# A change to a kernel

A Trainium2 kernel in raw Bass. Each change is traced through the code before it is run; then its result is given, and at the end why.

## The inputs

From the reference program:

~~~python
D_MODEL = 1024
BATCH = 1
SEQ = 2048
DEPTH = 1
DEC_BATCH = 1
DEC_SEQ = 64
PAST_LEN = 128
CHUNK = 64
CONV_CH = 512
CONV_WIDTH = 31
N_HEADS = 8
HEAD_DIM = 64
ATTN_W = N_HEADS * HEAD_DIM
MIX_W = CONV_CH + ATTN_W
IN_COLS = 2 * CONV_CH + 3 * ATTN_W
D_FF = 4 * D_MODEL
Q_BLOCK = 128
EPS = 1e-6
kernel_name = "hymba_conformer_stickbreaking_stream_step"
_drawn_inputs = setup_inputs
def setup_inputs(seed: int = 0) -> dict:
    key = jax.random.key(seed)
    ks = jax.random.split(key, 20)
    f32 = jnp.float32
    def nrm(k, shape, scale):
        return jax.random.normal(k, shape, f32) * scale
    return {
        "x_prompt": nrm(ks[0], (BATCH, SEQ, D_MODEL), 1.0),
        "x_sample": nrm(ks[1], (DEC_BATCH, DEC_SEQ, D_MODEL), 1.0),
        "cache_k": nrm(ks[2], (DEPTH, DEC_BATCH, PAST_LEN, N_HEADS, HEAD_DIM), 1.0),
        "cache_v": nrm(ks[3], (DEPTH, DEC_BATCH, PAST_LEN, N_HEADS, HEAD_DIM), 1.0),
        "state_conv": nrm(ks[4], (DEPTH, DEC_BATCH, CONV_WIDTH - 1, CONV_CH), 0.5),
        "g_mix": 1.0 + nrm(ks[5], (DEPTH, D_MODEL), 0.02),
        "w_in": nrm(ks[6], (DEPTH, D_MODEL, IN_COLS), D_MODEL ** -0.5),
        "w_dw": nrm(ks[7], (DEPTH, CONV_WIDTH, CONV_CH), CONV_WIDTH ** -0.5),
        "b_dw": nrm(ks[8], (DEPTH, CONV_CH), 0.02),
        "g_cn": 1.0 + nrm(ks[9], (DEPTH, CONV_CH), 0.02),
        "b_cn": nrm(ks[10], (DEPTH, CONV_CH), 0.02),
        "w_pw": nrm(ks[11], (DEPTH, CONV_CH, CONV_CH), CONV_CH ** -0.5),
        "g_q": 1.0 + nrm(ks[12], (DEPTH, HEAD_DIM), 0.02),
        "g_k": 1.0 + nrm(ks[13], (DEPTH, HEAD_DIM), 0.02),
        "w_out": nrm(ks[14], (DEPTH, MIX_W, D_MODEL), MIX_W ** -0.5),
        "g_ff": 1.0 + nrm(ks[15], (DEPTH, D_MODEL), 0.02),
        "w_ff1": nrm(ks[16], (DEPTH, D_MODEL, D_FF), D_MODEL ** -0.5),
        "w_ff2": nrm(ks[17], (DEPTH, D_FF, D_MODEL), D_FF ** -0.5),
    }
def setup_inputs(seed=0):
    import zlib
    import numpy as np
    out = dict(_drawn_inputs(seed))
    spreads = {}
    factors = {'b_dw': 3.84, 'g_cn': 6.157, 'b_cn': 6.816, 'g_q': 37.504, 'g_k': 7.89, 'g_ff': 3.448}
    for name, (base, spread) in spreads.items():
        noise = np.random.default_rng([zlib.crc32(name.encode()), seed]).standard_normal(out[name].shape)
        drawn = base * np.exp(spread * noise) if base else spread * noise
        out[name] = __import__('jax').numpy.asarray(drawn.astype(out[name].dtype))
    for name, factor in factors.items():
        out[name] = (out[name] * factor).astype(out[name].dtype)
    return out
~~~

## The kernel

This version passes the check below. Parts that the changes do not touch are left out, as marked.

~~~python
import concourse.bass as bass
from concourse import mybir
from collections import namedtuple
from contextlib import ExitStack
F32 = mybir.dt.float32
F32R = mybir.dt.float32r
ALU = mybir.AluOpType
ACT = mybir.ActivationFunctionType
AX = mybir.AxisListType
P = 128
D = 1024
KD = D // P
SEQ, DEC, PAST = 2048, 64, 128
NH, HD = 8, 64
AW = NH * HD
CC, CW = 512, 31
CB = CC // P
HIST = CW - 1
# ... lines 19 to 21 left out
CHUNK = 512
NC = SEQ // CHUNK
TMAX = CHUNK + DEC
SLAB = 1024
RAW = 4
RING = 8
GROUPS = 24
G_AG, G_K, G_V, G_Q, G_PW, G_OUT, G_FF = 0, 2, 3, 4, 5, 6, 8
# ... lines 30 to 36 stand in the diff
def splits(c):
    return [(0, TMAX // 2), (TMAX // 2, TMAX // 2)] if c == NC - 1 else [(0, CHUNK)]
def conv_pieces(c):
    return [(0, 0, CHUNK)] + ([(SMP, CHUNK, DEC)] if c == NC - 1 else [])
def passes(c):
    prompt = [[(P * i, P, CHUNK * c + P * (i + 1)) for i in (2 * p, 2 * p + 1)] for p in range(2)]
# ... lines 43 to 46 left out
Piece = namedtuple("Piece", "head p t q0 r a0 n diag last ends m x tg v ob")
def key_groups(a, n):
    blocks = [((a + x) // P, min(P, n - x)) for x in range(0, n, P)]
    return [blocks[x:x + 4] for x in range(0, len(blocks), 4)]
def round_heads(kind):
    return NH if kind else 2
def att_sequence(kind, pairs):
    seq, m, x, tg, v = [], 0, 0, 0, 0
    for head in range(round_heads(kind)):
        for p, pair in enumerate(pairs):
            parts = [(SLAB, 2 * SLAB), (0, SLAB)] if pair[0][2] > SLAB else [(0, SLAB)]
            for part, (a, b) in enumerate(parts):
                for t, (q0, r, keys) in enumerate(pair):
                    n = min(keys, b) - a
                    diag, last, ends = part == 0, part == len(parts) - 1, t == len(pair) - 1
# ... lines 62 to 67 left out
def behind(k, delay, pieces, first):
    j = k - delay
    if j < 0:
        return None if first else (-1, j + pieces)
    return (0, j) if j < pieces else None
def build(nc, x_prompt, x_sample, cache_k, cache_v, state_conv, g_mix, w_in, w_dw, b_dw, g_cn, b_cn, w_pw,
# ... lines 74 to 76 left out
    with ctx:
        base = (nc.sbuf_base + 31) // 32 * 32
        at = [base]
        def place(name, shape, dt=F32, offset=None):
            n = 4
            for s in shape[1:]:
                n *= s
            if offset is None:
                offset = at[0]
                at[0] += (n + 31) // 32 * 32
            return nc.alloc_sbuf_tensor_at(name, shape, dt, offset=offset)
# ... lines 88 to 90 left out
        w_hi = [place(f"w_hi{g}", [P, 4, SLAB], F32R, o_w + g * half) for g in range(2)]
        w_lo = [place(f"w_lo{g}", [P, 4, SLAB], F32R, o_w + g * half + half // 2) for g in range(2)]
        o_raw = at[0]
        w_raw = place("w_raw", [P, RAW, SLAB])
        resid = place("resid", [P, 5, D])
        o_h = at[0]
        hT_hi = place("hT_hi", [P, KD, TMAX], F32R)
        hT_lo = place("hT_lo", [P, KD, TMAX], F32R)
        o_mix = at[0]
        mixT_hi = place("mixT_hi", [P, KD, TMAX], F32R)
        mixT_lo = place("mixT_lo", [P, KD, TMAX], F32R)
        uT = place("uT", [P, CB, SMP + HIST + DEC])
        o_cv = at[0]
        cacc = place("cacc", [P, CB, CVW])
# ... lines 105 to 110 stand in the diff
        gk = place("gk", [P, HD])
        ident = place("ident", [P, P])
        ones = place("ones", [P, P])
        neghalf = place("neghalf", [P, 1])
        ssum = place("ssum", [P, 5])
# ... lines 116 to 123 stand in the diff
        raw_kq = place("raw_kq", [P, 2, AW], offset=o_t)
        sqr = place("sqr", [P, AW], offset=o_t + 4096)
        kn = place("kn", [P, 2, AW], offset=o_t + 6144)
        packed = place("packed", [P, 2, NH, P], F32R, o_t + 10240)
        vout = place("vout", [P, 2, AW], offset=o_ch)
# ... lines 129 to 137 left out
        cvout = place("cvout", [HIST, 2, CC], offset=o_t + 12288)
        hid_hi = place("hid_hi", [P, 4, TMAX], F32R, o_cv)
        hid_lo = place("hid_lo", [P, 4, TMAX], F32R, o_cv + 4 * TMAX * 4)
        frel = place("frel", [P, 2, BANK], offset=o_mix)
        fsq = place("fsq", [P, 2, BANK], offset=o_mix + 4096)
        KB, VB, QB = SEQ * 4, (SEQ // P) * P * 4, 2 * CHUNK * 4
# ... lines 144 to 151 stand in the diff
        of = place("of", [P, 2 * P], offset=o_cv + 4 * SLAB * 4 + 1024)
        crow = place("crow", [CW + 3, CC], offset=o_t)
        srow = place("srow", [HIST, CC], offset=o_t + 2048)
        ps = ctx.enter_context(nc.psum_tensor("ps", [P, 8, BANK], F32))
        k_d = nc.dram_tensor("k_scratch", [NH, P, SEQ], F32).ap()
# ... lines 157 to 160 left out
        def sem(name):
            return ctx.enter_context(nc.semaphore(name))
        raw_in = [sem(f"raw_in{j}") for j in range(RAW)]
        hi_done, lo_done = sem("hi_done"), sem("lo_done")
        consts, rows_in, vec_t, vec_ok, ch_start, gains_in = (sem(n) for n in (
            "consts", "rows_in", "vec_t", "vec_ok", "ch_start", "gains_in"))
        ck_in, cv_in, ck_hi, ck_lo, cv_hi, cv_lo, ckT_ps, ckT_ok, cache_out = (sem(n) for n in (
            "ck_in", "cv_in", "ck_hi", "ck_lo", "cv_hi", "cv_lo", "ckT_ps", "ckT_ok", "cache_out"))
        x_in = [sem(f"x_in{i}") for i in range(5)]
        grow_in, n_ss, n_var, n_rstd, n_xn, n_tp, n_hi, n_lo = (sem(n) for n in (
            "grow_in", "n_ss", "n_var", "n_rstd", "n_xn", "n_tp", "n_hi", "n_lo"))
        ag_ps, ag_sig, ag_u, hist_ok, taps = (sem(n) for n in ("ag_ps", "ag_sig", "ag_u", "hist_ok", "taps"))
        kvq_ps, kvq_cp, kq_sq, kq_ss, kq_var, kq_rs, kq_mul, kq_n, pk_hi, pk_lo, v_lo, kqT_ps, kqT_ok = (sem(n) for n in (
            "kvq_ps", "kvq_cp", "kq_sq", "kq_ss", "kq_var", "kq_rs", "kq_mul", "kq_n", "pk_hi", "pk_lo", "v_lo",
            "kqT_ps", "kqT_ok"))
        kn_out = [sem(f"kn_out{i}") for i in range(2)]
        vo_out = [sem(f"vo_out{i}") for i in range(2)]
        vp_out, kT_out, qT_out = sem("vp_out"), sem("kT_out"), sem("qT_out")
        sd_ok, nwt = sem("sd_ok"), sem("nwt")
        mean_ps, xc_ok, sq_ok, var_ps, var_ok, lnr_ok, yn_ok, sg_ok, cm_ok, c_hi, c_lo, cvo_ps, cvo_ok, cvo_out = (
            sem(n) for n in ("mean_ps", "xc_ok", "sq_ok", "var_ps", "var_ok", "lnr_ok", "yn_ok", "sg_ok", "cm_ok",
# ... lines 182 to 201 stand in the diff
                        return before, n
                    for key in before:
                        before[key] += n[key] * NH // round_heads(k)
            return before, None
        def att_counter(c, kind):
            before, cn = att_counts(c, kind)
            def cnt(what, n, it, rel):
                return it * cn[what] + (before[what] + rel * cn[what] + n)
            return cnt
        def turned(q):
            return q.tg + len(key_groups(q.a0, q.n))
        def aT_blocks(q, grp):
            return [(b - q.a0 // P + KD * (q.v % 2), w) for b, w in grp]
# ... lines 215 to 222 left out
        def evacuate(copy, sub, dst, grp, t, r, bank, done):
            w0 = grp[0][1]
            b0, n = grp[0][0], len(grp)
            same = [x for x in grp if x[1] == w0]
            parts = [(b0, len(same), w0, 0)]
            if len(same) < n:
                parts.append((b0 + len(same), 1, grp[-1][1], len(same)))
            for q, (b, m, w, k0) in enumerate(parts):
                o = dst[0:w, b:b + m, t * P:t * P + r]
                i = bank[0:w, k0 * r:(k0 + m) * r].rearrange("p (a b) -> p a b", a=m)
                ins = copy(o, i) if sub is None else copy(o, i, sub[0:w, b:b + m, t * P:t * P + r].bitcast(F32), ALU.subtract)
                if q == len(parts) - 1:
                    ins.then_inc(done, 1)
        def bank(k, r, x0, x1):
            return ps[0:r, 2 * (k % 2):2 * (k % 2) + 2, :].rearrange("p a b -> p (a b)")[:, x0:x1]
        block = ctx.enter_context(nc.Block())
        def att_outputs(c):
            kind = passes(c)[-1][0]
            before, n = att_counts(c, kind)
            return before["o"] + n["o"] * NH // round_heads(kind)
        @block.sync
        def _(sp):
            def load_slab(slab, src, width=None):
                j = slab % RAW
                if not isinstance(slab, int) or slab >= RAW:
                    sp.wait_ge(lo_done, slab - RAW + 1)
# ... lines 249 to 251 left out
                sp.dma_start(dst, src).then_inc(raw_in[j], 16)
# ... lines 253 to 257 left out
            def load_group(c, g):
                if c >= NC:
                    return
                for j in range(4):
                    slab = 4 * (GROUPS * c + g) + j
                    if g < G_K:
                        col = (j % 2) * CC + (2 * g + j // 2) * P
                        src = w_in_k[:, :, col:col + P]
                    elif g <= G_Q:
                        col = 2 * CC + {G_K: 1, G_V: 2, G_Q: 0}[g] * AW
                        src = w_in_k[:, 2 * j:2 * j + 2, col:col + AW]
                    elif g == G_PW:
                        src = w_pw_k[:, j, :]
# ... lines 271 to 278 stand in the diff
                    col = 4 * e + j
                    sl = bass.ts(col, P)
                    n = 4 * (GROUPS * c + G_FF) + 8 * e + j
                    sp.wait_ge(lo_done, n - RAW + 1)
                    sp.dma_start(w_raw[:, j, :].rearrange("p (a b) -> p a b", a=KD),
                                 w1_k[:, :, sl]).then_inc(raw_in[j], 16)
            def load_ff2(c, e):
                for j in range(4):
                    n = 4 * (GROUPS * c + G_FF + 1) + 8 * e + j
                    sp.wait_ge(lo_done, n - RAW + 1)
# ... lines 289 to 303 left out
            for c in range(NC):
# ... lines 305 to 307 left out
                for i, (q0, r) in enumerate(tl):
                    if c and i < 4:
                        sp.wait_ge(y_out[i], 16 * c)
                    src = x_prompt[0, t0 + q0:t0 + q0 + r, :] if i < 4 else x_sample[0]
                    sp.dma_start(resid[0:r, i, :], src).then_inc(x_in[i], 16)
# ... lines 313 to 362 left out
                for kind, pairs in passes(c):
                    cnt = att_counter(c, kind)
                    before, n = att_counts(c, kind)
                    def load_head(it, b):
                        h = 2 * it + b
                        k_b, v_b, q_b, done = a_k[b], a_v[b], a_q[b], at_in[b]
                        nk = CHUNK * (c + 1)
                        sp.dma_start(k_b[:, 0:nk].bitcast(F32), k_d[h, :, 0:nk]).then_inc(done, 16)
                        sp.dma_start(q_b[:, 0, :].bitcast(F32), q_d[h, :, t0:t0 + CHUNK]).then_inc(done, 16)
                        for p0 in (0, HD):
                            sp.dma_start(q_b[p0:p0 + HD, 1, :].bitcast(F32),
                                         q_d[h, HD - p0:P - p0, t0:t0 + CHUNK]).then_inc(done, 16)
                        sp.dma_start(v_b[:, 0:nk // P, :].bitcast(F32), v_d[h, :, 0:nk // P, :]).then_inc(done, 16)
                    def load_running():
                        done = at_in[0]
                        sp.dma_start(a_k[0][:, 0:NH * (PAST + DEC)].bitcast(F32).rearrange("p (h k) -> p h k", h=NH),
                                     ks_d.rearrange("h p k -> p h k")).then_inc(done, 16)
                        qv = [a_q[0][:, v, :].bitcast(F32).rearrange("p (h k) -> p h k", h=NH) for v in range(2)]
                        sp.dma_start(qv[0], q_d[:, :, SEQ:SEQ + DEC].rearrange("h p k -> p h k")).then_inc(done, 16)
                        for p0 in (0, HD):
                            sp.dma_start(qv[1][p0:p0 + HD],
                                         q_d[:, HD - p0:P - p0, SEQ:SEQ + DEC].rearrange("h p k -> p h k")).then_inc(done, 16)
                        for b, rows in ((0, P), (1, DEC)):
                            sp.dma_start(a_v[0][0:rows, b:2 * NH:2, :].bitcast(F32),
                                         vs_d[:, 0:rows, b, :].rearrange("h p k -> p h k")).then_inc(done, 16)
                    if kind == 0:
                        sp.wait_ge(o_lo, before["o"] + 1)
                        for b in range(2):
                            load_head(0, b)
                        with sp.Fori(1, NH // 2) as it:
                            for b in range(2):
                                sp.wait_ge(v_ps, cnt("v", (b + 1) * (n["v"] // 2), it, -1))
                                load_head(it, b)
                        slot0_free = cnt("v", n["v"] // 2, NH // 2 - 1, 0)
# ... lines 397 to 404 stand in the diff
                    load_ff1(c, e + 1)
                load_ff2(c, FFE - 1)
                load_group(c + 1, 0)
                load_group(c + 1, 1)
                for i, (q0, r) in enumerate(tl):
# ... lines 410 to 421 left out
        def _(pool):
            def split_lo(c, g, j, width=SLAB):
                n = 4 * (GROUPS * c + g) + j
                pool.wait_ge(hi_done, n + 1)
                nc.gpsimd.tensor_tensor(w_lo[g % 2][:, j, 0:width], w_raw[:, j, 0:width],
                                        w_hi[g % 2][:, j, 0:width].bitcast(F32), ALU.subtract).then_inc(lo_done, 1)
# ... lines 428 to 433 left out
            def norm(c, which):
                nb = norm_base(c, which)
                for i, (q0, r) in enumerate(tiles(c)):
# ... lines 437 to 439 left out
                    nc.gpsimd.tensor_scalar(rstd[0:r, i:i + 1], ssum[0:r, i:i + 1], 1.0 / D, EPS,
                                            ALU.mult, ALU.add).then_inc(n_var, 1)
                    pool.wait_ge(n_var, nb + i + 1)
                    nc.gpsimd.tensor_tensor(rstd[0:r, i:i + 1], rstd[0:r, i:i + 1], neghalf[0:r, :],
                                            ALU.pow).then_inc(n_rstd, 1)
            nc.gpsimd.memset(ident[:], 0.0).then_inc(consts, 1)
            nc.gpsimd.memset(ones[:], 1.0).then_inc(consts, 1)
            nc.gpsimd.memset(neghalf[:], -0.5).then_inc(consts, 1)
# ... lines 448 to 456 stand in the diff
                if c == 0:
                    split_lo_group(0, 0)
                norm(c, 0)
                split_lo_group(c, 1)
                split_lo_group(c, 2)
                kq0 = 8 * c
                for s, (sec, i, m) in enumerate(kvq_events(c)):
                    if m is not None:
# ... lines 465 to 467 left out
                        nc.gpsimd.tensor_scalar(hrs[0:rr, m % 2, :], hss[0:rr, m % 2, :], 1.0 / HD, EPS,
                                                ALU.mult, ALU.add).then_inc(kq_var, 1)
                        pool.wait_ge(kq_var, u + 1)
                        nc.gpsimd.tensor_tensor(hrs[0:rr, m % 2, :], hrs[0:rr, m % 2, :],
                                                neghalf[0:rr, :].to_broadcast([rr, NH]), ALU.pow).then_inc(kq_rs, 1)
                    if i < 4:
# ... lines 474 to 496 stand in the diff
                        with pool.Fori(1, rounds) as it:
                            steps(it, range(L))
                    steps(rounds - 1, range(L, L + 1))
                split_lo_group(c, G_OUT + 1)
                split_lo_group(c, G_FF)
                norm(c, 1)
                with pool.Fori(0, FFE - 1) as e:
                    for g in (G_FF + 1, G_FF + 2):
                        for j in range(4):
                            n = 4 * (GROUPS * c + g) + 8 * e + j
                            pool.wait_ge(hi_done, n + 1)
                            nc.gpsimd.tensor_tensor(w_lo[g % 2][:, j, :], w_raw[:, j, :],
                                                    w_hi[g % 2][:, j, :].bitcast(F32), ALU.subtract).then_inc(lo_done, 1)
# ... lines 510 to 512 left out
        def _(act):
            def split_hi(c, g, j, width=SLAB, e=None):
                act.wait_ge(raw_in[j], 16 * (GROUPS * c + g + 1) + (32 * e if e is not None else 0))
                nc.scalar.copy(w_hi[g % 2][:, j, 0:width], w_raw[:, j, 0:width]).then_inc(hi_done, 1)
# ... lines 517 to 558 left out
            for c in range(NC):
# ... lines 560 to 585 left out
                for s in range(len(evs) + 3):
                    if s < len(evs):
# ... lines 588 to 590 left out
                        src = ps[0:r, 4 + s % 4, :]
# ... lines 592 to 631 left out
                if c == NC - 1:
                    for q in range(2):
                        act.wait_ge(cvo_ps, q + 1)
                        nc.scalar.copy(cvout[:, q, :], ps[0:HIST, 4 + q, :]).then_inc(cvo_ok, 1)
                for n, (a, q0, w) in enumerate(conv_pieces(c)):
# ... lines 637 to 648 left out
                    for k in range(CB):
# ... lines 650 to 652 left out
                        nc.scalar.activation(csig[:, k % 2, 0:w], cacc[:, k, a:a + w], ACT.Sigmoid,
                                             bias=vecs[:, k, CW + 2:CW + 3], scale=vecs[:, k, CW + 1:CW + 2]).then_inc(sg_ok, 1)
                        nc.scalar.activation(cid[:, k % 2, 0:w], cacc[:, k, a:a + w], ACT.Identity,
                                             bias=vecs[:, k, CW + 2:CW + 3], scale=vecs[:, k, CW + 1:CW + 2]).then_inc(sg_ok, 1)
# ... lines 657 to 659 left out
                        nc.scalar.copy(cT_hi[:, k, a:a + w], cacc[:, k, a:a + w]).then_inc(c_hi, 1)
                split_hi_group(c, G_OUT)
                act.wait_ge(qT_out, 16 * (c + 1))
                for m in range(CB):
                    for n, (a, q0, w) in enumerate(conv_pieces(c)):
                        npc = len(conv_pieces(c))
# ... lines 666 to 698 stand in the diff
                            w = sum(x[1] for x in pairs[q.p])
                            act.wait_ge(v_ps, cnt("v", q.v + 1, it, rel))
                            act.wait_ge(o_lo, cnt("o", q.ob + 1, it, rel))
                            mine = q.head % 2 * HD
                            nc.scalar.copy(osb[mine:mine + HD, 0:w],
                                           ps[HD - mine:P - mine, 6 + q.ob % 2, 0:w]).then_inc(o_cp, 1)
# ... lines 705 to 713 stand in the diff
                    rounds = NH // round_heads(kind)
                    steps(0, range(L), first=True)
                    if rounds > 1:
                        with act.Fori(1, rounds) as it:
                            steps(it, range(L))
                    steps(rounds - 1, range(L, L + 4))
                split_hi_group(c, G_OUT + 1)
# ... lines 721 to 725 left out
                def hi_of(e, k):
                    j, s = k // ns, k % ns
                    s0, w = sp_[s]
                    act.wait_ge(f_sq, f1b + k + 1 + e * 4 * ns)
                    nc.scalar.copy(hid_hi[:, j, s0:s0 + w], fsq[:, k % 2, 0:w]).then_inc(f_hi, 1)
# ... lines 731 to 752 left out
        def _(dve):
            def norm(c, which):
# ... lines 755 to 758 left out
                for i in range(len(tl) + 1):
                    if i < len(tl):
# ... lines 761 to 764 left out
                        nc.vector.scalar_tensor_tensor(out=xn[0:r, i % 2, :], in0=resid[0:r, i, :],
                                                       scalar=rstd[0:r, i:i + 1], in1=g_row[0:r, :],
                                                       op0=ALU.mult, op1=ALU.mult).then_inc(n_xn, 1)
                    if i >= 1:
                        q0, r = tl[i - 1]
                        for hf in range(2):
                            dve.wait_ge(n_hi, 2 * (nb + i - 1) + hf + 1)
                            nc.vector.tensor_tensor(hT_lo[:, 4 * hf:4 * hf + 4, q0:q0 + r],
                                                    ps[:, 4 + hf, 0:4 * r].rearrange("p (a b) -> p a b", a=4),
                                                    hT_hi[:, 4 * hf:4 * hf + 4, q0:q0 + r].bitcast(F32),
# ... lines 775 to 782 stand in the diff
            dve.wait_ge(cv_hi, 1)
            nc.vector.tensor_tensor(vpack[:, :, HD:P], vout[:, 0, :].rearrange("p (h d) -> p h d", h=NH),
                                    vpack[:, :, 0:HD].bitcast(F32), ALU.subtract).then_inc(cv_lo, 1)
            for c in range(NC):
                tl = tiles(c)
# ... lines 788 to 791 left out
                if c:
                    dve.wait_ge(taps, TAPS * c)
                    nc.vector.tensor_copy(uT[:, :, 0:HIST], uT[:, :, CHUNK:CHUNK + HIST]).then_inc(hist_ok, 1)
                dve.wait_ge(hist_ok, 2 + c)
# ... lines 796 to 870 left out
                for n, (a, q0, w) in enumerate(conv_pieces(c)):
# ... lines 872 to 888 left out
                    nc.vector.tensor_tensor(ntmp[:, 0:w], ntmp[:, 0:w], lnv[:, 0:w], ALU.mult).then_inc(nwt, 1)
                    dve.wait_ge(nwt, 3 * lb + 3)
                    nc.vector.scalar_tensor_tensor(out=lnr[:, 0:w], in0=ntmp[:, 0:w], scalar=1.5, in1=lnr[:, 0:w],
                                                   op0=ALU.add, op1=ALU.mult).then_inc(lnr_ok, 1)
                    dve.wait_ge(lnr_ok, lb + 1)
                    dve.wait_ge(xc_ok, CB * (lb + 1))
                    for k in range(CB):
                        nc.vector.tensor_tensor(cacc[:, k, a:a + w], cacc[:, k, a:a + w], lnr[:, 0:w],
                                                ALU.mult).then_inc(yn_ok, 1)
                    for k in range(CB + 1):
                        if k < CB:
                            dve.wait_ge(sg_ok, 2 * (CB * lb + k + 1))
                            nc.vector.tensor_tensor(cacc[:, k, a:a + w], csig[:, k % 2, 0:w], cid[:, k % 2, 0:w],
                                                    ALU.mult).then_inc(cm_ok, 1)
                        if k >= 1:
                            dve.wait_ge(c_hi, CB * lb + k)
                            nc.vector.tensor_tensor(cT_lo[:, k - 1, a:a + w], cacc[:, k - 1, a:a + w],
                                                    cT_hi[:, k - 1, a:a + w].bitcast(F32), ALU.subtract).then_inc(c_lo, 1)
                npc = len(conv_pieces(c))
                for m in range(CB):
                    for n, (a, q0, w) in enumerate(conv_pieces(c)):
                        ev = CB * c + npc * m + n
                        dve.wait_ge(pw_hi, ev + 1)
                        nc.vector.tensor_tensor(mixT_lo[:, m, q0:q0 + w], ps[:, (ev - CB * c) % 4, 0:w],
                                                mixT_hi[:, m, q0:q0 + w].bitcast(F32), ALU.subtract).then_inc(pw_lo, 1)
                dve.wait_ge(consts, 6)
                if c == NC - 1:
                    dve.wait_ge(cvo_out, 32)
                for kind, pairs in passes(c):
                    cnt = att_counter(c, kind)
                    seq = att_sequence(kind, pairs)
                    L = len(seq)
                    def mask(k, it):
                        q = seq[k]
# ... lines 923 to 965 stand in the diff
                            w = sum(x[1] for x in pairs[q.p])
                            col = CHUNK if kind else pairs[q.p][0][0]
                            me = slice(q.head % 2 * HD, q.head % 2 * HD + HD)
                            blk = CB + q.head // 2 if kind else it + (CB + rel)
                            dst = mixT_hi[me, blk, col:col + w]
                            o = q.ob + 1
                            dve.wait_ge(o_cp, cnt("o", o, it, rel))
                            nc.vector.tensor_tensor(of[me, 0:w], ps[me, 6 + q.ob % 2, 0:w], osb[me, 0:w], ALU.add).then_inc(o_sum, 1)
                            dve.wait_ge(o_sum, cnt("o", o, it, rel))
                            nc.vector.tensor_copy(dst, of[me, 0:w]).then_inc(o_hi, 1)
                            dve.wait_ge(o_hi, cnt("o", o, it, rel))
                            nc.vector.tensor_tensor(mixT_lo[me, blk, col:col + w], of[me, 0:w], dst.bitcast(F32),
                                                    ALU.subtract).then_inc(o_lo, 1)
                    def steps(it, ks, first=False):
                        for k in ks:
# ... lines 981 to 989 stand in the diff
                    steps(0, range(L), first=True)
                    if rounds > 1:
                        with dve.Fori(1, rounds) as it:
                            steps(it, range(L))
                    steps(rounds - 1, range(L, L + 4))
                for hf in range(2):
                    for i, (q0, r) in enumerate(tl):
                        ev = hf * nt + i
                        dve.wait_ge(out_ps, 8 * c + ev + 1)
                        v = resid[0:r, i, hf * BANK:(hf + 1) * BANK]
                        nc.vector.tensor_tensor(v, ps[0:r, 4 + ev % 4, :], v, ALU.add).then_inc(out_add, 1)
# ... lines 1001 to 1003 left out
                def round_(e):
                    for k in range(4 * ns + 1):
                        if k < 4 * ns:
# ... lines 1007 to 1010 left out
                            nc.vector.tensor_tensor(fsq[:, k % 2, 0:w], frel[:, k % 2, 0:w], frel[:, k % 2, 0:w],
                                                    ALU.mult).then_inc(f_sq, 1)
                        if k >= 1:
                            j, s = (k - 1) // ns, (k - 1) % ns
                            s0, w = sp_[s]
                            dve.wait_ge(f_hi, f1b + k + e * 4 * ns)
                            nc.vector.tensor_tensor(hid_lo[:, j, s0:s0 + w], fsq[:, (k - 1) % 2, 0:w],
                                                    hid_hi[:, j, s0:s0 + w].bitcast(F32), ALU.subtract).then_inc(f_lo, 1)
                    for ev in range(2 * nt):
                        i, hf = ev // 2, ev % 2
# ... lines 1021 to 1027 left out
        def _(pe):
# ... lines 1029 to 1065 left out
            for c in range(NC):
# ... lines 1067 to 1077 left out
                for g in range(2):
                    for j in range(4):
# ... lines 1080 to 1082 left out
                        for s, (s0, w) in enumerate(sp_):
                            ev = (4 * g + j) * ns + s
                            old = ev - 4
# ... lines 1086 to 1162 left out
                for kind, pairs in passes(c):
                    cnt = att_counter(c, kind)
                    seq = att_sequence(kind, pairs)
                    L = len(seq)
                    loads = 16 * 5
                    loaded = loads * (NH // 2) * (c + kind)
                    def scores(k, it, first):
                        q = seq[k]
                        slot, q0, k0 = (0, q.head * DEC, q.head * (PAST + DEC)) if kind else (q.head, q.q0, q.a0)
# ... lines 1172 to 1178 stand in the diff
                                ins = nc.tensor.matmul(ps[0:q.r, 2 * (k % 2) + x // BANK, 0:w], a_q[slot][:, v, q0:q0 + q.r],
                                                       a_k[slot][:, k0 + x:k0 + x + w], start=v == 0, stop=v == 1)
# ... lines 1181 to 1197 stand in the diff
                        if not q.ends:
                            return
                        pair = pairs[q.p]
                        slot, v0 = (0, q.head * 2) if kind else (q.head, 0)
                        pe.wait_ge(t_lo, cnt("t", turned(q), it, rel))
                        if q.diag:
                            back = -1 if not first or q.ob else 0
                            pe.wait_ge(o_lo, cnt("o", q.ob + 1 + back, it, rel))
                        blocks = [b for grp in key_groups(q.a0, q.n) for b in grp]
                        width = sum(x[1] for x in pair)
                        for blk, w in blocks:
                            c0 = P * sum(x[2] <= blk * P for x in pair)
                            (own, _w), = aT_blocks(q, [(blk, w)])
                            for v, src in enumerate((aT_hi, aT_lo)):
# ... lines 1212 to 1214 left out
                        ins.then_inc(v_ps, 1)
# ... lines 1216 to 1229 left out
                pe.wait_ge(o_lo, att_outputs(c) + 1)
# ... lines 1231 to 1248 left out
                with pe.Fori(0, FFE) as e:
# ... lines 1250 to 1262 left out
                    for ev in range(2 * nt):
                        i, hf = ev // 2, ev % 2
# ... lines 1265 to 1297 left out
~~~

## The check

Each version is built for the chip and then run in the instruction-level simulator with its race detector on. The run must end, and the outputs must be finite and agree with the reference within bounds. A version can fail by a data race, a semaphore race, a deadlock, NaN or inf, wrong values, a read of memory that it has not written, or a refusal by the build. The simulator fills memory that was never written with NaN and refuses most reads of bytes that still belong to an earlier tile.

## Change 1, to the kernel above

~~~diff
--- before.py
+++ after.py
@@ -30,7 +30,7 @@
 FFE = FF // P // 4
 SMP = CHUNK + HIST
 CVW = SMP + DEC
-ACT_TABLE_LN_EXP = 6
+NO_LIMIT, EXCLUDED = 3e38, -1e4
 def tiles(c):
     t = [(P * i, P) for i in range(CHUNK // P)]
     return t + [(CHUNK, DEC)] if c == NC - 1 else t
@@ -105,6 +105,7 @@
         cT_lo = place("cT_lo", [P, CB, CVW], F32R, o_cv)
         o_ch = at[0]
         cT_hi = place("cT_hi", [P, CB, CVW], F32R)
+        o_grow = at[0]
         g_row = place("g_row", [P, D])
         vecs = place("vecs", [P, CB, CW + 3])
         gq = place("gq", [P, HD])
@@ -116,8 +117,7 @@
         rstd = place("rstd", [P, 5])
         hss = place("hss", [P, 2, NH])
         hrs = place("hrs", [P, 2, NH])
-        carry = place("carry", [P, 2])
-        past = place("past", [P, P])
+        limit = place("limit", [P, P])
         xn = place("xn", [P, 2, D], offset=o_cv)
         kqT = place("kqT", [P, NH, TMAX], F32R, o_mix)
         o_t = o_mix + NH * TMAX * 4
@@ -144,8 +144,9 @@
         a_k = [place(f"a_k{b}", [P, SEQ], F32R, o_h + b * KB) for b in range(2)]
         a_v = [place(f"a_v{b}", [P, SEQ // P, P], F32R, o_h + 2 * KB + b * VB) for b in range(2)]
         a_q = [place("a_q0", [P, 2, CHUNK], F32R, o_h + 2 * KB + 2 * VB),
-               place("a_q1", [P, 2, CHUNK], F32R, o_cv + 3 * SLAB * 4)]
-        sc = [place(f"sc{i}", [P, SLAB], F32, o_cv + i * SLAB * 4 if i < 3 else o_raw + 3 * SLAB * 4) for i in range(4)]
+               place("a_q1", [P, 2, CHUNK], F32R, o_grow)]
+        beta = [place(f"beta{i}", [P, SLAB], F32, o_raw + i * SLAB * 4) for i in range(4)]
+        stay = [place(f"stay{i}", [P, SLAB], F32, o_cv + i * SLAB * 4) for i in range(4)]
         aT_hi = place("aT_hi", [P, SEQ // P, 2 * P], F32R, o_w + half)
         aT_lo = place("aT_lo", [P, SEQ // P, 2 * P], F32R, o_w + half + half // 2)
         osb = place("osb", [P, 2 * P], offset=o_cv + 4 * SLAB * 4)
@@ -182,20 +183,19 @@
                              "c_hi", "c_lo", "cvo_ps", "cvo_ok", "cvo_out"))
         pw_ps, pw_hi, pw_lo, out_ps, out_add = (sem(n) for n in ("pw_ps", "pw_hi", "pw_lo", "out_ps", "out_add"))
         at_in = [sem(f"at_in{b}") for b in range(2)]
-        z_ps, z_msk, z_abs, s_exp, s_ln, s_lnm, s_p, s_fin, s_edge, s_scan, s_a, s_am, t_ps, t_hi, t_lo, v_ps, o_cp, o_sum, o_hi, o_lo = (
-            sem(n) for n in ("z_ps", "z_msk", "z_abs", "s_exp", "s_ln", "s_lnm", "s_p", "s_fin", "s_edge", "s_scan", "s_a",
-                             "s_am", "t_ps", "t_hi", "t_lo", "v_ps", "o_cp", "o_sum", "o_hi", "o_lo"))
+        z_ps, z_msk, s_sg, s_scan, s_a, t_ps, t_hi, t_lo, v_ps, o_cp, o_sum, o_hi, o_lo = (
+            sem(n) for n in ("z_ps", "z_msk", "s_sg", "s_scan", "s_a", "t_ps", "t_hi", "t_lo", "v_ps", "o_cp", "o_sum", "o_hi", "o_lo"))
         f1_ps, f_rel, f_sq, f_hi, f_lo, f2_ps, f2_add = (sem(n) for n in (
             "f1_ps", "f_rel", "f_sq", "f_hi", "f_lo", "f2_ps", "f2_add"))
         y_out = [sem(f"y_out{i}") for i in range(5)]
         def norm_base(c, which):
             return 2 * 4 * c + which * len(tiles(c))
         def att_counts(c, kind):
-            before = dict(z=0, m=0, e=0, x=0, t=0, v=0, o=0)
+            before = dict(z=0, m=0, x=0, t=0, v=0, o=0)
             for cc in range(NC):
                 for k, pairs in passes(cc):
                     seq = att_sequence(k, pairs)
-                    n = dict(z=len(seq), m=sum(q.diag for q in seq), e=sum(not q.diag for q in seq),
+                    n = dict(z=len(seq), m=sum(q.diag for q in seq),
                              x=sum(not q.last for q in seq), t=sum(len(key_groups(q.a0, q.n)) for q in seq),
                              v=sum(q.ends for q in seq), o=seq[-1].ob + 1)
                     if (cc, k) == (c, kind):
@@ -271,8 +271,6 @@
                     elif g < G_FF:
                         hf = g - G_OUT
                         src = w_out_k[:, 2 * j:2 * j + 2, hf * BANK:(hf + 1) * BANK]
-                        if hf == 1 and j == RAW - 1:
-                            sp.wait_ge(o_lo, att_outputs(c) + 1)
                     load_slab(slab, src, CC if g == G_PW else None)
             def load_ff1(c, e):
                 for j in range(4):
@@ -397,8 +395,9 @@
                     else:
                         sp.wait_ge(v_ps, slot0_free)
                         load_running()
+                sp.wait_ge(o_lo, att_outputs(c) + 1)
+                load_group(c, G_OUT + 1)
                 load_gain(c, 1)
-                load_group(c, G_OUT + 1)
                 load_ff1(c, 0)
                 with sp.Fori(0, FFE - 1) as e:
                     load_ff2(c, e)
@@ -448,9 +447,9 @@
             pool.wait_ge(consts, 3)
             nc.gpsimd.affine_select(out=ident[:], in_=ident[:], compare_op=ALU.not_equal, fill=1.0, base=0,
                                     pattern=[[-1, P]], channel_multiplier=1).then_inc(consts, 1)
-            nc.gpsimd.memset(past[:], 1.0).then_inc(consts, 1)
+            nc.gpsimd.memset(limit[:], NO_LIMIT).then_inc(consts, 1)
             pool.wait_ge(consts, 5)
-            nc.gpsimd.affine_select(out=past[:], in_=past[:], compare_op=ALU.is_gt, fill=0.0, base=0,
+            nc.gpsimd.affine_select(out=limit[:], in_=limit[:], compare_op=ALU.is_gt, fill=EXCLUDED, base=0,
                                     pattern=[[-1, P]], channel_multiplier=1).then_inc(consts, 1)
             for c in range(NC):
                 nt = len(tiles(c))
@@ -474,23 +473,20 @@
                         g = {"k": G_V, "v": G_Q, "q": G_PW}[sec]
                         split_lo(c, g, i, CC if g == G_PW else SLAB)
                 split_lo_group(c, G_OUT)
-                pool.wait_ge(consts, 6)
                 for kind, pairs in passes(c):
                     cnt = att_counter(c, kind)
                     seq = att_sequence(kind, pairs)
                     L = len(seq)
-                    def mask(k, ready, done, it, rel):
+                    def weights(k, it, rel):
                         q = seq[k]
-                        if q.diag:
-                            pool.wait_ge(ready, cnt("z", k + 1, it, rel))
-                            v = sc[k % 4][0:q.r, q.n - q.r:q.n]
-                            nc.gpsimd.tensor_tensor(v, v, past[0:q.r, 0:q.r], ALU.mult).then_inc(done, 1)
+                        v, n = beta[k % 4], q.n
+                        pool.wait_ge(s_scan, cnt("z", k + 1, it, rel))
+                        nc.gpsimd.tensor_tensor(v[0:q.r, 0:n - 1], v[0:q.r, 0:n - 1], stay[k % 4][0:q.r, 1:n],
+                                                ALU.mult).then_inc(s_a, 1)
                     def steps(it, ks, first=False):
                         for k in ks:
-                            if k < L:
-                                mask(k, s_ln, s_lnm, it, 0)
                             if at_ := behind(k, 1, L, first):
-                                mask(at_[1], s_a, s_am, it, at_[0])
+                                weights(at_[1], it, at_[0])
                     rounds = NH // round_heads(kind)
                     steps(0, range(L), first=True)
                     if rounds > 1:
@@ -666,33 +662,33 @@
                         ev = CB * c + npc * m + n
                         act.wait_ge(pw_ps, ev + 1)
                         nc.scalar.copy(mixT_hi[:, m, q0:q0 + w], ps[:, (ev - CB * c) % 4, 0:w]).then_inc(pw_hi, 1)
-                act.add_instruction(mybir.InstLoadActFuncSet(name=nc.get_next_instruction_name(), engine=act.engine,
-                                                             act_func_set_id=ACT_TABLE_LN_EXP, ins=[], outs=[]))
                 if c == NC - 1:
                     act.wait_ge(cvo_out, 32)
                 for kind, pairs in passes(c):
                     cnt = att_counter(c, kind)
                     seq = att_sequence(kind, pairs)
                     L = len(seq)
-                    def softplus(k, it, first):
+                    def sigmoids(k, it, first):
                         q = seq[k]
-                        v = sc[k % 4][0:q.r, 0:q.n]
                         if q.diag:
                             act.wait_ge(z_msk, cnt("m", q.m + 1, it, 0))
                         else:
                             act.wait_ge(z_ps, cnt("z", k + 1, it, 0))
                         if old := behind(k, 4, L, first):
                             act.wait_ge(t_ps, cnt("t", turned(seq[old[1]]), it, old[0]))
-                        nc.scalar.activation(v, bank(k, q.r, 0, q.n), ACT.Abs).then_inc(z_abs, 1)
-                        act.wait_ge(z_abs, cnt("z", k + 1, it, 0))
-                        nc.scalar.activation(v, v, ACT.Exp, scale=-1.0).then_inc(s_exp, 1)
-                        act.wait_ge(s_exp, cnt("z", k + 1, it, 0))
-                        nc.scalar.activation(v, v, ACT.Ln, bias=1.0).then_inc(s_ln, 1)
-                    def weights(k, it, rel):
+                        if old := behind(k, 2, L, first):
+                            act.wait_ge(s_scan, cnt("z", old[1] + 1, it, old[0]))
+                        z = bank(k, q.r, 0, q.n)
+                        nc.scalar.activation(stay[k % 4][0:q.r, 0:q.n], z, ACT.Sigmoid, scale=-1.0)
+                        nc.scalar.activation(beta[k % 4][0:q.r, 0:q.n], z, ACT.Sigmoid).then_inc(s_sg, 1)
+                    def turned_hi(k, it, rel, first):
                         q = seq[k]
-                        v = sc[k % 4][0:q.r, 0:q.n]
-                        act.wait_ge(s_scan, cnt("z", k + 1, it, rel))
-                        nc.scalar.activation(v, v, ACT.Exp).then_inc(s_a, 1)
+                        for gi, grp in enumerate(key_groups(q.a0, q.n)):
+                            act.wait_ge(t_ps, cnt("t", q.tg + gi + 1, it, rel))
+                            if q.t == 0 and gi == 0 and not (first and q.v < 2):
+                                act.wait_ge(v_ps, cnt("v", q.v - 1, it, rel))
+                            evacuate(nc.scalar.copy, None, aT_hi, aT_blocks(q, grp), q.t, q.r,
+                                     ps[:, 4 + (q.tg + gi) % 2, :], t_hi)
                     def output(k, it, rel):
                         q = seq[k]
                         if q.last and q.ends:
@@ -705,9 +701,9 @@
                     def steps(it, ks, first=False):
                         for k in ks:
                             if k < L:
-                                softplus(k, it, first)
-                            if at_ := behind(k, 1, L, first):
-                                weights(at_[1], it, at_[0])
+                                sigmoids(k, it, first)
+                            if at_ := behind(k, 2, L, first):
+                                turned_hi(at_[1], it, at_[0], first)
                             if at_ := behind(k, 4, L, first):
                                 output(at_[1], it, at_[0])
                     act.wait_ge(lo_done, 4 * (GROUPS * c + G_OUT + 1))
@@ -775,8 +771,8 @@
                                                     ALU.subtract).then_inc(n_lo, 1)
             dve.wait_ge(gains_in, 32)
             nc.vector.tensor_scalar(gq[:], gq[:], HD ** -0.5, None, ALU.mult).then_inc(hist_ok, 1)
-            nc.vector.memset(uT[:, :, 0:HIST], 0.0).then_inc(hist_ok, 1)
-            nc.vector.memset(carry[:], 0.0).then_inc(o_lo, 1)
+            nc.vector.memset(uT[:, 0, 0:HIST], 0.0).then_inc(o_lo, 1)
+            nc.vector.memset(uT[:, 1:CB, 0:HIST], 0.0).then_inc(hist_ok, 1)
             dve.wait_ge(ck_hi, 1)
             nc.vector.tensor_tensor(packed[:, 0, :, HD:P], kn[:, 0, :].rearrange("p (h d) -> p h d", h=NH),
                                     packed[:, 0, :, 0:HD].bitcast(F32), ALU.subtract).then_inc(ck_lo, 1)
@@ -923,43 +919,27 @@
                         if q.diag:
                             dve.wait_ge(z_ps, cnt("z", k + 1, it, 0))
                             v = bank(k, q.r, q.n - q.r, q.n)
-                            nc.vector.tensor_tensor(v, v, past[0:q.r, 0:q.r], ALU.mult).then_inc(z_msk, 1)
-                    def log_weights(k, it, rel):
+                            nc.vector.tensor_tensor(v, v, limit[0:q.r, 0:q.r], ALU.min).then_inc(z_msk, 1)
+                    def products(k, it, rel):
                         q = seq[k]
-                        v, r, n = sc[k % 4], q.r, q.n
-                        if q.diag:
-                            dve.wait_ge(s_lnm, cnt("m", q.m + 1, it, rel))
-                        else:
-                            dve.wait_ge(s_ln, cnt("z", k + 1, it, rel))
-                        nc.vector.scalar_tensor_tensor(out=v[0:r, 0:n], in0=bank(k, r, 0, n), scalar=0.0,
-                                                       in1=v[0:r, 0:n], op0=ALU.min, op1=ALU.subtract).then_inc(s_p, 1)
-                        dve.wait_ge(s_p, cnt("z", k + 1, it, rel))
-                        init = 0.0
+                        v, r, n = stay[k % 4], q.r, q.n
+                        dve.wait_ge(s_sg, cnt("z", k + 1, it, rel))
+                        init = 1.0
                         if not q.diag:
-                            dve.wait_ge(s_scan, cnt("z", k - len(pairs[q.p]) + 1, it, rel))
-                            nc.vector.tensor_tensor(v[0:r, n - 1:n], v[0:r, n - 1:n], carry[0:r, q.t:q.t + 1],
-                                                    ALU.add).then_inc(s_edge, 1)
-                            dve.wait_ge(s_edge, cnt("e", k - q.m + 1, it, rel))
-                            init = v[0:r, n - 1:n]
-                        ins = nc.vector.tensor_tensor_scan(v[0:r, 0:n - 1][:, ::-1], v[0:r, 0:n - 1][:, ::-1],
-                                                           bank(k, r, 1, n)[:, ::-1], init, ALU.add, ALU.subtract)
-                        if q.last:
-                            ins.then_inc(s_scan, 1)
-                        else:
-                            ins.then_inc(s_fin, 1)
-                            dve.wait_ge(s_fin, cnt("x", q.x + 1, it, rel))
-                            nc.vector.tensor_tensor(carry[0:r, q.t:q.t + 1], v[0:r, 0:1], bank(k, r, 0, 1),
-                                                    ALU.subtract).then_inc(s_scan, 1)
-                    def split_turned(k, it, rel, first):
+                            before_ = len(pairs[q.p])
+                            dve.wait_ge(s_scan, cnt("z", k - before_ + 1, it, rel))
+                            init = stay[(k - before_) % 4][0:r, 0:1]
+                            edge = beta[k % 4][0:r, n - 1:n]
+                            nc.vector.tensor_tensor(edge, edge, init, ALU.mult)
+                        nc.vector.tensor_tensor_scan(v[0:r, 0:n][:, ::-1], v[0:r, 0:n][:, ::-1],
+                                                     ones[0:r, 0:1].to_broadcast([r, n]), init,
+                                                     ALU.mult, ALU.mult).then_inc(s_scan, 1)
+                    def turned_lo(k, it, rel):
                         q = seq[k]
                         for gi, grp in enumerate(key_groups(q.a0, q.n)):
-                            src, mine = ps[:, 4 + (q.tg + gi) % 2, :], aT_blocks(q, grp)
-                            dve.wait_ge(t_ps, cnt("t", q.tg + gi + 1, it, rel))
-                            if q.t == 0 and gi == 0 and not (first and q.v < 2):
-                                dve.wait_ge(v_ps, cnt("v", q.v - 1, it, rel))
-                            evacuate(nc.vector.tensor_copy, None, aT_hi, mine, q.t, q.r, src, t_hi)
                             dve.wait_ge(t_hi, cnt("t", q.tg + gi + 1, it, rel))
-                            evacuate(nc.vector.tensor_tensor, aT_hi, aT_lo, mine, q.t, q.r, src, t_lo)
+                            evacuate(nc.vector.tensor_tensor, aT_hi, aT_lo, aT_blocks(q, grp), q.t, q.r,
+                                     ps[:, 4 + (q.tg + gi) % 2, :], t_lo)
                     def output(k, it, rel):
                         q = seq[k]
                         if q.last and q.ends:
@@ -981,9 +961,9 @@
                             if k < L:
                                 mask(k, it)
                             if at_ := behind(k, 1, L, first):
-                                log_weights(at_[1], it, at_[0])
+                                products(at_[1], it, at_[0])
                             if at_ := behind(k, 2, L, first):
-                                split_turned(at_[1], it, at_[0], first)
+                                turned_lo(at_[1], it, at_[0])
                             if at_ := behind(k, 4, L, first):
                                 output(at_[1], it, at_[0])
                     rounds = NH // round_heads(kind)
@@ -1172,7 +1152,7 @@
                         if k == 0 or (not kind and seq[k - 1].head != q.head):
                             pe.wait_ge(at_in[slot], it * loads + loaded + (16 * 6 if kind else loads))
                         if old := behind(k, 2, L, first):
-                            pe.wait_ge(s_scan, cnt("z", old[1] + 1, it, old[0]))
+                            pe.wait_ge(s_sg, cnt("z", old[1] + 1, it, old[0]))
                         for x in range(0, q.n, BANK):
                             w = min(BANK, q.n - x)
                             for v in range(2):
@@ -1181,17 +1161,14 @@
                         ins.then_inc(z_ps, 1)
                     def turn(k, it, rel, first):
                         q = seq[k]
-                        if q.diag:
-                            pe.wait_ge(s_am, cnt("m", q.m + 1, it, rel))
-                        else:
-                            pe.wait_ge(s_a, cnt("z", k + 1, it, rel))
+                        pe.wait_ge(s_a, cnt("z", k + 1, it, rel))
                         for gi, grp in enumerate(key_groups(q.a0, q.n)):
                             if not (first and q.tg + gi < 2):
                                 pe.wait_ge(t_lo, cnt("t", q.tg + gi - 1, it, rel))
                             for x, (blk, w) in enumerate(grp):
                                 s0 = blk * P - q.a0
                                 ins = nc.tensor.transpose(ps[0:w, 4 + (q.tg + gi) % 2, x * q.r:(x + 1) * q.r],
-                                                          sc[k % 4][0:q.r, s0:s0 + w], ident[0:q.r, 0:q.r])
+                                                          beta[k % 4][0:q.r, s0:s0 + w], ident[0:q.r, 0:q.r])
                             ins.then_inc(t_ps, 1)
                     def values(k, it, rel, first):
                         q = seq[k]
~~~

### Trace

1. Hunks in order.
   - The constants `NO_LIMIT, EXCLUDED` replace the table id.
   - `o_grow` marks the address of `g_row`. `carry` is dropped and `past` becomes `limit`.
   - `a_q1` moves from o_cv+12288 to `o_grow`. `beta0..3` lie on the four `w_raw` slabs, and `stay0..3` lie at o_cv.
   - The semaphore list becomes z_ps, z_msk, s_sg, s_scan, s_a, t_*, and so on. The count `e` is dropped.
   - On SP, `load_group(c, G_OUT + 1)` and `load_gain(c, 1)` move behind a wait on `o_lo`.
   - Pool gets the `limit` constant, and `weights` replaces two masks.
   - ACT gets two Sigmoids and `turned_hi`, and the explicit table load goes.
   - On DVE, the `uT` memset is split to seed `o_lo`, the mask is a `min`, `products` replaces `log_weights`, and `turned_lo` keeps only the low part.
   - On PE, `scores` waits on `s_sg`, and `turn` waits on `s_a` and reads `beta`.

2. Is the arithmetic the same function? The reversed scan gives stay'[i] = init · Π stay[i..n-1]. Pool forms `beta[0:n-1] * stay[1:n]`, so key j gets beta_j times the product over the later keys. Column n-1 gets beta alone on a diagonal piece (init 1.0). Otherwise it gets beta·init through `nc.vector.tensor_tensor(edge, edge, init, ALU.mult)`. The old carry held the sum over the later slab; `stay[(k - before_) % 4][0:r, 0:1]` is that product. It agrees.

3. Does the mask keep its meaning? `limit` stays 3e38 (below fp32 maximum) where p > i, and is -1e4 elsewhere. After `min`, an excluded logit gives beta 0 and stay 1. With the gains scaled by 37.5 and 7.89 the logits reach hundreds, so stay may underflow to 0. Only products of values in [0,1] follow: no log, no division, no inf·0. `z` is the sole PSUM input of that DVE instruction, with an fp32 output, which the Trainium skill's PSUM page allows.

4. Scan operands: in0 and output are the same reversed view, element for element. in1 is `ones[0:r, 0:1].to_broadcast([r, n])`, a stride-0 view as already used for `neghalf`. init is a number or a [r,1] column, both used before. All start at partition 0, so the two-quadrant hazard does not arise. `ones` is written at consts 2, and DVE waits `consts, 6`.

5. `stay` lifetimes, with L = 8 for c = 0, 1 and the sample, and 16 for c = 2, 3. All are multiples of 4, so slots continue across `Fori` trips. Take k = 6 in c = 2. It writes stay[2], last used by piece 2. Readers of that slot are scan 2, Pool weights 2, and products 4 (init, before_ = 2). ACT waits `t_ps` through piece 2, which follows s_a of 2, and `behind(k, 2...)` waits s_scan of piece 4. All three are covered. Without that second wait the init read would be exposed; it closes exactly there. At it = 1, k = 0, the wait names (-1, L-2), again correct.

6. `beta` lifetimes: piece k overwrites slot k%4 after `t_ps` of k-4, the transposes being the last readers. The edge write carries no increment, but the scan after it does, and DVE is a strict FIFO by the skill's PSUM page. Is issue order being taken for completion order? That page states FIFO, not that later completion implies earlier. The kernel's `evacuate` already signals only on its second part for the 128+64 groups, so the same engine property carries a passing result. The first Sigmoid relies on it on ACT, and the split `uT` memset on DVE. No same-engine read follows the edge write.

7. `beta` over `w_raw`: 4 × 4096 bytes fit `[P, RAW, SLAB]`. Group G_OUT is the last loaded; ACT has `act.wait_ge(lo_done, 4 * (GROUPS * c + G_OUT + 1))` before `steps`, so both splits have read the slabs. The next loads into them are G_OUT+1, now behind `sp.wait_ge(o_lo, att_outputs(c) + 1)`. The +1 is the seed memset. The final o_lo follows o_cp, v_ps, t_lo, t_ps, so every transpose has read `beta`. ACT and Pool ask for that group only after their own attention steps, so SP's later load makes no cycle.

8. `stay` over the convolution region: it spans o_cv to +16384, while `osb` begins at +16384. Remaining readers of cT_lo and cT_hi are the pointwise matmuls; ACT's first Sigmoid waits z_ps or z_msk, which PE reaches after those. `xn` of the second norm is written by DVE after its own drain through output L-1, so Pool has finished reading.

9. `a_q1` over `g_row`: 2·512·4 = 4096 = 1024·4, so `vecs` is untouched. Its first load must follow norm(c, 0)'s reads. `load_head` also overwrites `hT`; the waits stand in omitted SP lines, but data must already have passed from norm through K, V and Q to the scratch stores being read back. `load_gain(c, 1)` follows the o_lo wait, after every score matmul.

10. PSUM z banks: PE writes pair k%2 after s_sg of k-2. That increment sits on the second Sigmoid, and the mask precedes through z_msk. `products` no longer touches PSUM. In banks 4 and 5, ACT copies after t_ps, DVE subtracts after t_hi, PE rewrites after t_lo. ACT and DVE never hold one bank together.

11. Does DVE's write of `aT_lo` lose its v_ps guard? ACT waits `v_ps` at t == 0, gi == 0, then increments t_hi, which DVE awaits. The order passes through. At a kind or chunk start the wait is skipped, but ACT's `output` of the final piece has already awaited v_ps.

12. Could the shift of the copies to ACT deadlock? At trip k ACT needs z_msk(k) and s_scan(k-2). DVE issues products(k-2) in trip k-1, after mask(k-1) and before turned_lo(k-3), which needs ACT's trip k-1. turned_hi(k-2) needs t_ps(k-2), from s_a(k-2), from s_scan(k-2). Every edge points to an earlier trip. PE's `steps` is left out, but delays of one or two for `turn` both fit. The drains cover it: ACT to L+3, Pool L, DVE to L+3.

13. Leftovers: the hist_ok seed still totals 2 and o_lo totals 1. Removing Pool's `consts, 6` is harmless, since Pool no longer reads the mask. Sigmoid ran earlier without an explicit table load. `e`, `carry`, `s_fin` have no printed user left.

14. Weighing: no fault survived. The riskiest new access is the init read of `stay[(k-2)%4]`, closed by ACT's two-back s_scan wait. Remaining doubt lies in the unsignalled edge and Sigmoid writes and in the omitted SP waits. The forecast is a pass.

Verdict before the run: it passes the check (chance of passing: 85 in 100).

### Result

The version passed the check.

## Why change 1 passed

A near version failed with a data race:

~~~text
RaceCondition: Single-core race (core 0)
WRITE(vpack_82) without proper synchronization with prior op WRITE(of_112) which is DVE instruction #3, but this WRITE is only synchronized with DVE instructions through #0.
Prior Instruction I-5563 : DVE Memset out=[dt.float32@of_112_set:[[256, 128], [1, 1]]] mode=Const constant=0  update:S[o_lo]++1
Current Instruction I-2438 : ACT TensorCopy wait:S[cv_in]>=16 out=[dt.float32r@vpack_82_set:[[1024, 128], [128, 8], [1, 64]]] in=[dt.float32@vout_81_set:[[1024, 128], [1, 512]]]  update:S[cv_hi]++1
~~~

From that version to this one:

~~~diff
--- before.py
+++ after.py
@@ -192,9 +192,9 @@
             return 2 * 4 * c + which * len(tiles(c))
         def att_counts(c, kind):
-            before = dict(z=0, m=0, e=0, x=0, t=0, v=0, o=0)
+            before = dict(z=0, m=0, x=0, t=0, v=0, o=0)
             for cc in range(NC):
                 for k, pairs in passes(cc):
                     seq = att_sequence(k, pairs)
-                    n = dict(z=len(seq), m=sum(q.diag for q in seq), e=sum(not q.diag for q in seq),
+                    n = dict(z=len(seq), m=sum(q.diag for q in seq),
                              x=sum(not q.last for q in seq), t=sum(len(key_groups(q.a0, q.n)) for q in seq),
                              v=sum(q.ends for q in seq), o=seq[-1].ob + 1)
@@ -772,6 +772,6 @@
             dve.wait_ge(gains_in, 32)
             nc.vector.tensor_scalar(gq[:], gq[:], HD ** -0.5, None, ALU.mult).then_inc(hist_ok, 1)
-            nc.vector.memset(uT[:, :, 0:HIST], 0.0).then_inc(hist_ok, 1)
-            nc.vector.memset(of[:, 0:1], 0.0).then_inc(o_lo, 1)
+            nc.vector.memset(uT[:, 0, 0:HIST], 0.0).then_inc(o_lo, 1)
+            nc.vector.memset(uT[:, 1:CB, 0:HIST], 0.0).then_inc(hist_ok, 1)
             dve.wait_ge(ck_hi, 1)
             nc.vector.tensor_tensor(packed[:, 0, :, HD:P], kn[:, 0, :].rearrange("p (h d) -> p h d", h=NH),
~~~

Removing `carry` took away the write that gave `o_lo` its first increment. Waits such as `sp.wait_ge(o_lo, before["o"] + 1)` still need it, so the seed moved to some other write. That is where the near version broke.

The near version used `nc.vector.memset(of[:, 0:1], 0.0).then_inc(o_lo, 1)`. By the message, those bytes overlap `vpack`, which ACT fills after waiting for `cv_in`. ACT was synchronized with DVE only through #0, and the memset is #3, so two writes were unordered.

The passing version seeds from `nc.vector.memset(uT[:, 0, 0:HIST], 0.0).then_inc(o_lo, 1)`. `uT` has its own `place` without an offset, and these zeros were needed anyway. The other blocks keep `hist_ok`: `gq` and `uT[:, 1:CB, 0:HIST]` give the 2 that `dve.wait_ge(hist_ok, 2 + c)` needs at c = 0. Both memsets precede that wait in DVE order.

The deciding rule, that two engines' writes to the same bytes need an order, comes from the message. The dropped `e` count is inert, since its only printed user went.

On a chip. No chip run of this version is shown, and a pass in the simulator leaves that open.

The trace in hindsight. The forecast was right, but no step asked which bytes the new `o_lo` seed touches; step 13 only recounted totals (2 and 1, correct) and step 6 mentioned the split memset.

Step 5 is false in "products 4 (init, before_ = 2)": in c = 2 pieces 0, 1 are diagonal, 2, 3 not, 4, 5 diagonal, so piece 4 starts from 1.0. Piece 2 reads stay[0], which piece 4 overwrites. Also false there: "Without that second wait the init read would be exposed". Piece 4 waits `z_msk`, whose mask DVE issues after products(2); not run. Step 14 leans on it again, though the two-back wait does cover that read. Step 12's "Every edge points to an earlier trip" is false as well: `z_msk` of k, and `t_hi` of k-2, are given and awaited in the same trip; the issue order inside the trip still leaves no cycle in the printed lines.

Step 9 rested on omitted SP waits, step 12 on PE's omitted `steps`. The pass settles both, and step 6's unsignalled writes, for the checker only.

To carry over. When a removed buffer's initial memset also seeded a semaphore, check that the seed's new target shares no bytes with an early write by another engine that nothing orders with it, and that every semaphore still reaches its awaited count.
